# Hybrid transformer block: two gated FFNs around an SSD and attention mixer

A Trainium2 kernel in Tile, and a series of changes to it. Each change is traced through the code, then its result is given.

Activations stay in SBUF as `x`, and each weight matmul in `mm3` and `run` goes as three F32R products of high and low parts made on ScalarE and VectorE. Weights arrive as jobs in `ws.jobs`: `get` splits jobs in list order up to `ws.look` ahead and issues later loads once they come within their lead, on `nc.sync` or as accumulating DMAs on `nc.gpsimd`. "raw" tiles have four slots, and `ws.raws` holds a load back until the job four entries earlier has been split. In each FFN, "P" units multiply weight combinations with activation combinations that `XCombos` builds partly from `self.xw`, gated results go into the `h_tiles` tiles, and "D" steps multiply those with the down weights block by block. Each tag has a fixed number of slots, a tile gets its slot at its first write, and the slot is freed after the last access.

## The inputs

The reference program's inputs, by name, type and shape:

~~~text
x: float32 [1, 512, 1024]
ffn1_norm: float32 [1, 1024]
ffn1_w_gate: float32 [1, 1024, 2816]
ffn1_w_up: float32 [1, 1024, 2816]
ffn1_w_down: float32 [1, 2816, 1024]
mix_norm: float32 [1, 1024]
w_in: float32 [1, 1024, 4112]
conv_w: float32 [1, 4, 1536]
conv_b: float32 [1, 1536]
dt_bias: float32 [1, 16]
a_log: float32 [1, 16]
d_skip: float32 [1, 16]
ssd_norm: float32 [1, 1024]
rel_bias: float32 [1, 8, 513]
w_out: float32 [1, 1536, 1024]
ffn2_norm: float32 [1, 1024]
ffn2_w_gate: float32 [1, 1024, 2816]
ffn2_w_up: float32 [1, 1024, 2816]
ffn2_w_down: float32 [1, 2816, 1024]
final_norm: float32 [1024]
~~~

## The kernel

This version passes the check below. Parts that the changes do not touch are left out, as marked.

~~~python
from contextlib import ExitStack
import concourse.bass as bass
import concourse.tile as tile
from concourse import mybir
from concourse._compat import with_exitstack
from concourse.masks import make_identity
F32 = mybir.dt.float32
F32R = mybir.dt.float32r
I32 = mybir.dt.int32
AF = mybir.ActivationFunctionType
ALU = mybir.AluOpType
P = 128
SEQ = 512
D = 1024
KD = D // P
DFF = 2816
NF = DFF // P
EPS = 1e-5
NH = 16
HD = 64
AH = 8
NC = SEQ // P
NEG = -3.0e38
FILL1 = ['v', 'z0', 'z1', 'z2', 'z3', 'q0', 'z4', 'z5', 'z6', 'z7', 'q1']
FILL2 = ['q2', 'q3']
RATE1, RATE2, NPRE = 72, 48, 8
NL = 3
C_F1, C_MIX, C_F2, C_FIN, C_SSD = 0, 8, 16, 24, 32
C_CW, C_CB, C_DS, C_DTB, C_AL = 40, 88, 100, 108, 124
NPAR = 140
@with_exitstack
def hybrid_block(ctx: ExitStack, tc, xT, par, wgu1, wd1, win, wdt, wv, wo, rbt, wgu2, wd2, out):
    nc = tc.nc
    V, S, G, T = nc.vector, nc.scalar, nc.gpsimd, nc.tensor
    pool = ctx.enter_context(tc.tile_pool(name="sb", bufs=1))
    psp = ctx.enter_context(tc.tile_pool(name="ps", bufs=1, space=bass.MemoryType.PSUM))
    uid = [0]
    def sb(tag, shape, dt=F32, bufs=1):
        uid[0] += 1
        return pool.tile(shape, dt, tag=tag, name=f"{tag}_{uid[0]}", bufs=bufs)
    def mmps():
        uid[0] += 1
        return psp.tile([P, SEQ], F32, tag="mm", name=f"mm_{uid[0]}", bufs=3)
    def aux():
        uid[0] += 1
        return psp.tile([P, SEQ], F32, tag="aux", name=f"aux_{uid[0]}", bufs=5)
    def f(ap):
        return ap.bitcast(F32)
    pt = sb("par", [P, NPAR])
    x = sb("x", [P, KD, SEQ])
    S.dma_start(out=pt, in_=par)
    ones = sb("ones", [P, P])
    G.memset(ones, 1.0)
    ident = sb("ident", [P, P])
    make_identity(nc, ident)
    warm = aux()
    for n in range(10):
        T.matmul(warm[:, 0:P], lhsT=ones, rhs=ones, start=True, stop=True)
    onesr = sb("onesr", [P, P], F32R)
    S.copy(out=onesr, in_=ones)
    dtw = sb("dtw", [P, KD, 16])
    tri = sb("tri", [P, P])
    cst = sb("s48", [P, 3, P], F32R)
    gt, onl = cst[:, 0], cst[:, 1:3]
    G.affine_select(out=tri, in_=ones, pattern=[[1, P]], base=0, channel_multiplier=-1,
                    compare_op=ALU.is_ge, fill=0.0)
    gtf = sb("fa", [P, P], bufs=3)
    G.affine_select(out=gtf, in_=ones, pattern=[[-1, P]], base=-1, channel_multiplier=1,
                    compare_op=ALU.is_ge, fill=0.0)
    S.copy(out=gt, in_=gtf)
    onf = sb("fs", [P, 2, P], bufs=2)
    G.memset(onf, 0.0)
    G.memset(onf[:, 0, 0:HD], 1.0)
    G.memset(onf[:, 1, HD:P], 1.0)
    S.copy(out=onl, in_=onf)
    def load(dram, n, c):
        raw = sb("raw", [P, n, c], bufs=4)
        nc.sync.dma_start(out=raw, in_=dram)
        return raw
    def wsplit(src):
        hi = sb("whi", list(src.shape), F32R, bufs=4)
        S.copy(out=hi, in_=src)
        lo = sb("wlo", list(src.shape), F32R, bufs=4)
        V.tensor_tensor(out=lo, in0=src, in1=f(hi), op=ALU.subtract)
        return hi, lo
    class Job:
        def __init__(self, split, *moves):
            self.split, self.moves, self.parts, self.holds = split, list(moves), None, self
        def move(self, ahead, force=False):
            while self.moves and (force or ahead <= self.moves[0][0]):
                lead, after, fn = self.moves[0]
                if after == "raw":
                    after = ws.raws[-4] if len(ws.raws) > 3 else None
                    if not after or after.parts is not None:
                        ws.raws.append(self.holds)
                if after and after.parts is None:
                    assert not force
                    return
                fn()
                self.moves.pop(0)
    class Stream:
        def __init__(self):
            self.jobs, self.done, self.used, self.look, self.raws = [], 0, 0, 3, []
        def add(self, dram, n, c):
            sub = SEQ // c
            raw = []
            jobs = []
            for a in range(0, n, sub):
                moves = [(5, "raw", lambda: raw.append(load(dram, n, c)))] if a == 0 else []
                jobs.append(Job(lambda a=a: wsplit(raw[0][:, a:min(n, a + sub)]), *moves))
            jobs[0].holds = jobs[-1]
            self.jobs += jobs
        def get(self):
            i = self.used
            self.used += 1
            while self.done < min(len(self.jobs), i + 1 + self.look):
                job = self.jobs[self.done]
                job.move(0, True)
                job.parts = job.split()
                self.done += 1
            for n in range(self.done, min(len(self.jobs), i + 12)):
                self.jobs[n].move(n - i)
            return self.jobs[i].parts
    ws = Stream()
    def mm3(ps, sh, sl, mh, ml, start, stop, skip=False):
        T.matmul(ps, lhsT=sh, rhs=mh, start=start, stop=False, skip_group_check=skip)
        T.matmul(ps, lhsT=sh, rhs=ml, start=False, stop=False, skip_group_check=skip)
        T.matmul(ps, lhsT=sl, rhs=mh, start=False, stop=stop, skip_group_check=skip)
    def split_act(src, wcol, hi, lo):
        S.activation(out=hi, in_=src, func=AF.Copy, scale=wcol)
        V.scalar_tensor_tensor(out=lo, in0=src, scalar=wcol, in1=f(hi), op0=ALU.mult, op1=ALU.subtract)
    def add_squares(acc, src, first):
        if first:
            S.activation(out=acc, in_=src, func=AF.Square)
        else:
            sq = sb("fh", [P, SEQ], bufs=2)
            S.activation(out=sq, in_=src, func=AF.Square)
            V.tensor_tensor(out=acc, in0=acc, in1=sq, op=ALU.add)
# ... lines 139 to 153 left out
    def rstd_rows(ps, m, n):
        v = sb("rq_v", [P, m])
        V.tensor_scalar(out=v, in0=ps[:, 0:m], scalar1=1.0 / n, scalar2=EPS, op0=ALU.mult, op1=ALU.add)
        return rsqrt_tiny(v, m)
    def rstd_begin(acc, n):
        ps = aux()
        for t in range(NC):
            T.matmul(ps[:, t:t + 1], lhsT=acc[:, t * P:(t + 1) * P], rhs=ones[:, 0:1], start=True, stop=True)
        r = rstd_rows(ps, NC, n)
        return diag_parts(r, NC, sb("s51", [P, NC, P], F32R), sb("acc", [P, NC, P], F32R)), r
    def diag_parts(r, n, dh, dl):
        W3 = [P, n, P]
        rh = sb("rq_h", [P, n], F32R)
        V.tensor_copy(out=rh, in_=r)
        rl = sb("rq_t", [P, n])
        V.tensor_tensor(out=rl, in0=r, in1=f(rh), op=ALU.subtract)
        for d, c in ((dh, f(rh)), (dl, rl)):
            V.tensor_tensor(out=d, in0=ident.unsqueeze(1).broadcast_to(W3), in1=c.unsqueeze(2).broadcast_to(W3),
                            op=ALU.mult)
        return dh, dl
    def spread(ps, dg):
        for n, d in enumerate(dg):
            T.matmul(ps, lhsT=onesr, rhs=d.rearrange("p a b -> p (a b)"), start=(n == 0), stop=(n == 1))
    def rstd_end(dg):
        pb = aux()
        spread(pb, dg)
        rs = sb("rstd", [P, SEQ], bufs=2)
        S.copy(out=rs, in_=pb)
        return rs
    def xw_pair(k):
        t = sb(f"xw{k}", [P, 2, SEQ], F32R)
        return t[:, 0], t[:, 1]
    def xw_tiles():
        p = [xw_pair(k) for k in range(KD)]
        return [hi for hi, _ in p], [lo for _, lo in p]
    wide = {}
    GROUPS = {22: 8, 36: 4, 40: 4, 44: 4, 52: 4}
    def group(i):
        for g, n in GROUPS.items():
            if g <= i < g + n:
                return g
        return None
    def wide_tile(g, dt=F32R):
        if g not in wide or wide[g][0] != dt:
            wide[g] = dt, sb(f"s{g}", [P, GROUPS[g], SEQ], dt)
        return wide[g][1]
    def slot(i, shape=None, dt=F32R):
        g = group(i)
        if g is not None:
            t = wide_tile(g, dt)[:, i - g]
            if shape:
                t = t[:, 0:shape[1] * shape[2]].rearrange("p (a b) -> p a b", a=shape[1])
            return t
        return sb(f"s{i}", shape or [P, SEQ], dt)
    def xw_slot(k):
        return lambda: xw_pair(k)
    HS = SEQ // 2
    LO, HI = slice(0, HS), slice(HS, SEQ)
    ND = NF // 2
    HSLOT = (36, 44, 22, 26)
    BLOCKS = ((0, 4), (4, 8), (8, 11))
    turn = [0]
    def usplit(src):
        i = turn[0] % 4
        turn[0] += 1
        hi = sb(f"xw{2 * i}", list(src.shape), F32R)
        S.copy(out=hi, in_=src)
        lo = sb(f"xw{2 * i + 1}", list(src.shape), F32R)
        V.tensor_tensor(out=lo, in0=src, in1=f(hi), op=ALU.subtract)
        return hi, lo
    def program(plain, n_last):
        if plain == 1:
            out = [("A11", 0), ("A21", 0), ("A12", 0), ("P1", 1), ("P5", 1), ("A22", 0), ("P6", 1), ("P2", 1), ("P7", 1)]
        else:
            out = [(a, d) for d in range(plain) for a in ("A11", "A21", "A12", "A22")]
            out += [(p, plain) for p in ("P5", "P1", "P6", "P2", "P7")]
        out = [("P", p, d) for p, d in out]
        for d in range(plain + 1, ND):
            out += [("P", p, e) for p, e in (("P5", d), ("P1", d), ("P3", d - 1), ("P4", d - 1), ("P6", d), ("P2", d),
                                             ("P7", d))]
            for n in range(2):
                if d == BLOCKS[n][1]:
                    out += [("D", n, o, c) for o in range(KD) for c in range(2)]
        out += [("D", 2, 0, 0), ("P", "P3", ND - 1), ("P", "P4", ND - 1), ("D", 2, 1, 0), ("D", 2, 0, 1), ("D", 2, 1, 1)]
        return out + [("D", 2, o, c) for o in range(2, KD - n_last) for c in range(2)]
    def ffn_weights(wgu, wd, plain, n_last=0):
        bufs, jobs = {}, {}
        def view(d):
            if d not in bufs:
                t = wide_tile((40, 52)[d // 2 % 2], F32)[:, 2 * (d % 2):2 * (d % 2) + 2]
                bufs[d] = t.rearrange("p a (k c) -> p a k c", c=P)
            return bufs[d]
        def whole(key, src):
            def go():
                bufs[key] = sb("raw", [P, 2, 4, P], bufs=4)
                nc.sync.dma_start(out=bufs[key], in_=src)
            return go
        def first(d):
            return lambda: nc.sync.dma_start(out=view(d), in_=wgu[d, 2])
        def more(get, src):
            return lambda: G.dma_start(out=get(), in_=src, accum_op=ALU.add)
        for step in program(plain, n_last):
            if step[0] == "P":
                p, d = step[1:]
                sum_ = lambda d=d: view(d)
                A = wgu[d]
                if p[0] == "A":
                    n = ("A11", "A12", "A21", "A22").index(p)
                    j = Job(lambda k=(p, d): usplit(bufs[k]), (6, "raw", whole((p, d), A[n])))
                elif p == "P1":
                    j = Job(lambda d=d: usplit(bufs["g", d]), (6, "raw", whole(("g", d), A[0])))
                elif p == "P2":
                    j = Job(lambda d=d: usplit(bufs["g2", d]), (5, "raw", whole(("g2", d), A[1])))
                elif p == "P4":
                    j = Job(lambda d=d: usplit(bufs["u2", d]), (5, "raw", whole(("u2", d), A[3])))
                elif p == "P5":
                    j = Job(lambda d=d: usplit(view(d)), (9, jobs.get(("P3", d - 4)), first(d)),
                            (7, None, more(sum_, A[3])))
                elif p == "P6":
                    j = Job(lambda d=d: usplit(view(d)), (6, jobs["P5", d], more(sum_, A[0])))
                elif p == "P7":
                    j = Job(lambda d=d: usplit(bufs["g", d]), (6, jobs["P1", d], more(lambda d=d: bufs["g", d], A[2])))
                else:
                    j = Job(lambda d=d: usplit(view(d)), (6, jobs["P6", d], more(sum_, A[1])))
                jobs[p, d] = j
                if p == "P7":
                    jobs["P1", d].holds = j
                ws.jobs.append(j)
            else:
                n, o, c = step[1:]
                if c == 0:
                    a, b = 2 * BLOCKS[n][0], 2 * BLOCKS[n][1]
                    at = len(ws.jobs)
                    ws.add(wd[o, :, a:b, :], b - a, P)
                    late = ws.jobs.pop() if (n, o) in ((2, 0), (2, 1)) else None
                    if late:
                        jobs["late", o] = late
                elif ("late", o) in jobs and n == 2:
                    ws.jobs.append(jobs["late", o])
    class XCombos:
        def __init__(self, wcol):
            self.wcol = wcol
            it = iter(list(range(4, 22)) + list(range(30, 36)))
            two = lambda: (slot(next(it)), slot(next(it)))
            self.b1, self.b2, self.t23 = [[two() for _ in range(4)] for _ in range(3)]
            self.xw = wide_tile(22, F32)
        def half(self, t, j):
            return [p[:, (j % 2) * HS:(j % 2 + 1) * HS] for p in t[j // 2]]
        def col(self, k):
            return pt[:, self.wcol + k:self.wcol + k + 1]
        def base(self, src, k):
            split_act(src, self.col(k), *(self.b1 + self.b2)[k])
        def weigh(self, src, k):
            if k < 4:
                S.activation(out=self.xw[:, k], in_=src, func=AF.Copy, scale=self.col(k))
            else:
                V.tensor_scalar(out=self.xw[:, k], in0=src, scalar1=self.col(k), scalar2=None, op0=ALU.mult)
        def sum1(self):
            x1 = self.xw[:, 0:4]
            V.tensor_tensor(out=x1[:, :, LO], in0=x1[:, :, LO], in1=x1[:, :, HI], op=ALU.subtract)
        def sums23(self):
            x1, x2 = self.xw[:, 0:4], self.xw[:, 4:8]
            V.tensor_tensor(out=x1[:, :, HI], in0=x2[:, :, HI], in1=x1[:, :, HI], op=ALU.subtract)
            V.scalar_tensor_tensor(out=x2[:, :, HI], in0=x2[:, :, HI], scalar=-1.0, in1=x1[:, :, LO], op0=ALU.mult,
                                   op1=ALU.subtract)
        def sum4(self):
            x2 = self.xw[:, 4:8]
            V.scalar_tensor_tensor(out=x2[:, :, LO], in0=x2[:, :, HI], scalar=-1.0, in1=x2[:, :, LO], op0=ALU.mult,
                                   op1=ALU.subtract)
        def split(self, d, src):
            S.copy(out=d[0], in_=src)
            V.tensor_tensor(out=d[1], in0=src, in1=f(d[0]), op=ALU.subtract)
        def parts1(self):
            for k in range(4):
                self.split([p[:, HI] for p in self.b1[k]], self.xw[:, k, LO])
        def two(self, dst):
            return [p.rearrange("p (a b) -> p a b", a=2) for p in dst]
        def parts23(self, k):
            self.split(self.two(self.t23[k]), self.xw[:, k::4, HI])
        def parts4(self):
            self.t4 = [(slot(2 * i), slot(2 * i + 1)) for i in range(2)]
            for i in range(2):
                self.split(self.two(self.t4[i]), self.xw[:, 4 + 2 * i:6 + 2 * i, LO])
        def moving(self, p, k):
            if p == "P4":
                return self.half(self.t4, k)
            if p[0] == "A":
                return (self.b1, self.b2)[p in ("A12", "A22")][k]
            t, h = {"P1": (self.b1, LO), "P5": (self.b1, HI), "P2": (self.b2, LO), "P3": (self.b2, HI),
                    "P6": (self.t23, HI), "P7": (self.t23, LO)}[p]
            return [a[:, h] for a in t[k]]
    def ffn(xc, n_plain, early, after, last=None, n_last=0):
        st = {}
        hh, hl = {}, {}
        rs = []
        early = early(rs)
        def h_tiles(d):
            q = HSLOT[d % 4]
            th, tl = [wide_tile(group(q))[:, i - group(q):i - group(q) + 2] for i in (q, q + 2)]
            for j in range(2):
                hh[2 * d + j], hl[2 * d + j] = th[:, j], tl[:, j]
            return th, tl
        def plain(p, d):
            if p == "A11":
                st["A1", d] = [mmps(), aux() if d else mmps()]
            elif p == "A21":
                st["A2", d] = [mmps(), mmps()] if d else [aux(), aux()]
            wh, wl = ws.get()
            for k in range(4):
                for j in range(2):
                    mm3(st["A" + p[1], d][j], wh[:, j, k], wl[:, j, k], *xc.moving(p, k), p[2] == "1" and k == 0,
                        p[2] == "2" and k == 3)
# ... lines 366 to 378 left out
        def run(p, d):
            if d not in st:
                st[d] = dict(X=mmps(), L=aux(), H=aux(), c=slot(49 + 2 * (d % 2), None, F32))
            e = st[d]
            wh, wl = ws.get()
            ps = e[{"P2": "L", "P5": "H", "P3": "H"}.get(p, "X")]
            for j in range(2):
                for k in range(4):
                    mh, ml = xc.moving(p, k)
                    for n, (sw, m) in enumerate(((wh, mh), (wh, ml), (wl, mh))):
                        T.matmul(ps[:, j * HS:(j + 1) * HS], lhsT=sw[:, j, k], rhs=m,
                                 start=(p in ("P1", "P2", "P5") and j == 0 and k == 0 and n == 0),
                                 stop=(k == 3 and n == 2), skip_group_check=True)
            if p == "P1":
                e["a"] = sb("fa", [P, SEQ], bufs=3)
                S.copy(out=e["a"], in_=ps)
            elif p == "P6":
                e["b"] = sb("fu", [P, SEQ], bufs=2)
                S.copy(out=e["b"], in_=ps)
            elif p == "P7":
                S.copy(out=e["c"], in_=ps)
                V.tensor_tensor(out=e["a"], in0=e["L"], in1=e["a"], op=ALU.add)
                V.tensor_tensor(out=e["c"], in0=e["H"], in1=e["c"], op=ALU.add)
            elif p == "P3":
                V.tensor_tensor(out=e["b"], in0=e["H"], in1=e["b"], op=ALU.add)
                e["s"] = []
                for t, h in (("a", LO), ("b", HI)):
# ... lines 406 to 410 left out
                    V.tensor_tensor(out=s3, in0=s3, in1=rs[1][:, h].unsqueeze(1).broadcast_to([P, 2, HS]), op=ALU.mult)
                    e["s"].append(s)
            elif p == "P4":
                th, tl = h_tiles(d)
# ... lines 415 to 421 left out
        def add(o, ps):
            V.tensor_tensor(out=x[:, o], in0=x[:, o], in1=ps, op=ALU.add)
        pss = {}
        for i, step in enumerate(program(n_plain, n_last)):
            if step[0] == "P":
                if step[1][0] == "A":
                    plain(*step[1:])
                else:
                    run(*step[1:])
                done = next(early, None)
                if done is not None:
                    plain_end(done)
                continue
            n, o, c = step[1:]
            if c == 0:
                pss[o] = mmps()
            a, b = 2 * BLOCKS[n][0], 2 * BLOCKS[n][1]
            wh, wl = ws.get()
            for k in range(a + 4 * c, min(a + 4 * c + 4, b)):
                mm3(pss[o], wh[:, (k - a) % 4], wl[:, (k - a) % 4], hh[k], hl[k], k == a, k == b - 1)
            if c == 1:
                add(o, pss[o])
                if n == 2:
                    after(o)
        if last:
            a, b = 2 * BLOCKS[2][0], 2 * BLOCKS[2][1]
            last([hh[k] for k in range(a, b)], [hl[k] for k in range(a, b)])
    x2, accs = [], []
    def after1(o):
        if o == 0:
            x2.extend(xw_tiles())
            accs.append(sb("acc", [P, SEQ]))
        split_act(x[:, o], pt[:, C_MIX + o:C_MIX + o + 1], x2[0][o], x2[1][o])
        add_squares(accs[0], x[:, o], o == 0)
    ffn_weights(wgu1, wd1, 2)
    raw0 = sb("raw", [P, 2, 4, P], bufs=4)
    ws.raws.append(ws.jobs[0])
    for n in range(2):
        nc.sync.dma_start(out=x[:, 2 * n], in_=xT[:, 2 * n])
        nc.sync.dma_start(out=raw0[:, :, 2 * n:2 * n + 2], in_=wgu1[0, 0, :, :, 2 * n:2 * n + 2])
        nc.sync.dma_start(out=x[:, 2 * n + 1], in_=xT[:, 2 * n + 1])
    ws.jobs[1].move(0, True)
    nc.sync.dma_start(out=x[:, 4:6], in_=xT[:, 4:6])
    ws.jobs[2].move(0, True)
    nc.sync.dma_start(out=x[:, 6:8], in_=xT[:, 6:8])
    S.dma_start(out=dtw, in_=wdt)
    dwb = sb("s50", [P, 2, KD, 32], F32R)
    dw, dw0 = dwb[:, 0], dwb[:, 1]
    G.memset(f(dw0), 0.0)
    xc1 = XCombos(C_F1)
    def first_unit():
        turn[0] = 1
        hi, lo = [sb(f"xw{i}", [P, 2, 4, P], F32R) for i in range(2)]
        for n in range(2):
            xc1.base(x[:, 2 * n], 2 * n)
            k = slice(2 * n, 2 * n + 2)
            S.copy(out=hi[:, :, k], in_=raw0[:, :, k])
            V.tensor_tensor(out=lo[:, :, k], in0=raw0[:, :, k], in1=f(hi[:, :, k]), op=ALU.subtract)
            xc1.base(x[:, 2 * n + 1], 2 * n + 1)
        return hi, lo
    ws.jobs[0].split, ws.jobs[0].moves = first_unit, []
    def rstd_both(rs, dg):
        pb = aux()
        spread(pb, dg)
        for scale in (1.0, -0.5):
            r = sb("rstd", [P, SEQ], bufs=2)
            S.activation(out=r, in_=pb, func=AF.Copy, scale=scale)
            rs.append(r)
    def early1(rs):
        for k in range(4, 8):
            xc1.base(x[:, k], k)
        yield
        acc = sb("acc", [P, SEQ])
        for k in range(KD):
            add_squares(acc, x[:, k], k == 0)
        ws.look = 2
        yield
        dg, _ = rstd_begin(acc, D)
        ws.look = 3
        yield
        rstd_both(rs, dg)
        yield 0
        for k in range(KD):
            xc1.weigh(x[:, k], k)
        yield
# ... lines 507 to 521 left out
        yield
    ws.look = 1
    ffn(xc1, 2, early1, after1)
    xh, xl = x2
    ZT, XT, BT, CT, QT, KT = 0, 8, 16, 18, 20, 24
# ... lines 527 to 529 left out
    for t in FILL1 + FILL2:
        order += ['v'] if t == 'v' else [ZT + int(t[1])] if t[0] == 'z' else [QT + int(t[1]), KT + int(t[1])]
    for t in order:
        if t == 'v':
            for i in range(4):
                ws.add(wv[:, 2 * i:2 * i + 2, :], 2, SEQ)
        else:
            ws.add(win[t], KD, P)
    for o in range(KD):
        ws.add(wo[o, :, 0:8, :], 8, P)
    for o in range(0, KD, 2):
        ws.add(wo[o:o + 2, :, 8:12, :].rearrange("o p k c -> p o k c"), 2, 4 * P)
    def proj_gen(ah, al, done):
        ps = mmps()
        for k in range(KD):
            if k % 4 == 0:
                wh, wl = ws.get()
            mm3(ps, wh[:, k % 4], wl[:, k % 4], ah[k], al[k], k == 0, k == KD - 1)
            if k % 2 == 1 and k < KD - 1:
                yield
        done(ps)
        yield
    def conv(ci, dst, ps):
        u = sb("fa", [P, SEQ], bufs=3)
        V.tensor_tensor(out=u, in0=ps, in1=rs, op=ALU.mult)
        y = sb("fs", [P, SEQ], bufs=2)
        def cw(j):
            return pt[:, C_CW + 12 * j + ci:C_CW + 12 * j + ci + 1]
        S.activation(out=y, in_=u, func=AF.Identity, scale=cw(3), bias=pt[:, C_CB + ci:C_CB + ci + 1])
        for j in (2, 1, 0):
            d = 3 - j
            V.scalar_tensor_tensor(out=y[:, d:SEQ], in0=u[:, 0:SEQ - d], scalar=cw(j), in1=y[:, d:SEQ],
                                   op0=ALU.mult, op1=ALU.add)
        S.activation(out=dst, in_=y, func=AF.Silu)
    bf, cf, btk, cbm = [], [], [], []
    def bc(g):
        tiles = [slot(8 + 4 * g + i, None, F32) for i in range(2)]
        gens = [proj_gen(xh, xl, lambda ps, i=i: conv(8 + 2 * i + g, tiles[i], ps)) for i in range(2)]
        for i in (0, 0, 0, 1, 1, 1, 0, 1):
            next(gens[i], None)
            yield
        bf.append(tiles[0])
        cf.append(tiles[1])
    def bc_products(g):
        pa = aux()
# ... lines 575 to 577 left out
        S.copy(out=th.rearrange("p c n -> p (c n)"), in_=pa[:, 0:384])
        btk.append(th)
        pa = aux()
        for c in range(NC):
# ... lines 582 to 584 left out
        V.tensor_tensor(out=t, in0=pa.rearrange("p (c l) -> p c l", c=NC),
                        in1=tri.unsqueeze(1).broadcast_to([P, NC, P]), op=ALU.mult)
        cbm.append(t)
    Y = [slot(i, None, F32) for i in range(8)]
    def gate(i, ps):
        a = sb("fa", [P, SEQ], bufs=3)
        V.tensor_tensor(out=a, in0=ps, in1=rs, op=ALU.mult)
        z = sb("fs", [P, SEQ], bufs=2)
        S.activation(out=z, in_=a, func=AF.Silu)
        V.tensor_tensor(out=Y[i], in0=Y[i], in1=z, op=ALU.mult)
        add_squares(acc3, Y[i], i == 0)
    prev = [None, None]
    def ssd_decay(st):
        g, c = st["g"], st["c"]
        st["r"] = []
        for q in range(2):
            h0 = 8 * g + 4 * q
            for src, tag in ((dah, "fu"), (dal, "fh")):
                r = sb(tag, [P, 4, P], F32R, bufs=2)
                G.tensor_tensor(out=r, in0=f(src[:, c, h0:h0 + 4]).unsqueeze(2).broadcast_to([P, 4, P]),
                                in1=tri.unsqueeze(1).broadcast_to([P, 4, P]), op=ALU.mult)
                st["r"].append(r)
    def ssd_in(st):
        g, c = st["g"], st["c"]
# ... lines 609 to 620 left out
    def ssd_mask(st):
# ... lines 622 to 624 left out
        for q in range(2):
# ... lines 626 to 629 left out
            E = slot(40 + q, None, F32)
# ... lines 631 to 635 left out
            V.tensor_tensor(out=m.rearrange("p (h l) -> p h l", h=4), in0=E4,
                            in1=cbm[g][:, c].unsqueeze(1).broadcast_to([P, 4, P]), op=ALU.mult)
            st["m"].append(m)
        if c < NC - 1:
            dd = slot(38 + c % 2, None, F32)
# ... lines 641 to 675 left out
    def ssd_state(st):
# ... lines 677 to 683 left out
        if c == 0:
            S.copy(out=nw, in_=pst)
        else:
            V.tensor_tensor(out=nw.rearrange("p (h d) -> p h d", h=8), in0=prev[g].rearrange("p (h d) -> p h d", h=8),
                            in1=cd[:, c, heads].unsqueeze(2).broadcast_to([P, 8, HD]), op=ALU.mult)
# ... lines 689 to 691 left out
    def do_v():
        vps = [mmps(), mmps(), mmps(), aux()]
        for k in range(KD):
            wh, wl = ws.get()
            for t in range(4):
                ts_ = slice(t * P, (t + 1) * P)
# ... lines 698 to 700 left out
        for t in range(4):
# ... lines 702 to 706 left out
            V.tensor_tensor(out=vt[:, :, 1:3], in0=a4, in1=f(vt[:, :, 0::3]), op=ALU.subtract)
            vs.append(vt)
        yield
    qk = [[], [], [], []]
    def do_qk(j, n, ps):
# ... lines 712 to 715 left out
        if n == 0:
# ... lines 717 to 720 left out
            qk[j] += t
        else:
            t = [slot(i) for i in sl[2:]] + [slot(52 + j)]
            hi = sb("fs", [P, SEQ], F32R, bufs=2)
# ... lines 725 to 731 left out
    def qk_gen(j):
        for n in range(2):
            yield from proj_gen(xh, xl, lambda ps: do_qk(j, n, ps))
    def fill_by(names):
        for t in names:
            if t == 'v':
                yield from do_v()
            elif t[0] == 'z':
                yield from proj_gen(xh, xl, lambda ps: gate(int(t[1]), ps))
            else:
                yield from qk_gen(int(t[1]))
    def fill1():
        yield from bc(1)
        for i in range(4, 8):
            yield from proj_gen(xh, xl, lambda ps: conv(i, Y[i], ps))
        yield from fill_by(FILL1)
    class Filler:
        def __init__(self, gen, total, slots):
            self.gen, self.rate, self.due = gen, total / slots, 0.0
        def __call__(self):
            self.due += self.rate
            while self.due >= 0.5:
                self.due -= 1.0
                next(self.gen, None)
# ... lines 756 to 829 left out
    for n in range(8):
        nxt = steps[n + 1] if n < 7 else None
        if n == 3:
            bc_products(1)
# ... lines 834 to 847 left out
    def bias_tile(hd):
        traw = sb("fu", [P, SEQ], bufs=2)
        S.dma_start(out=traw, in_=rbt[hd])
        tb = sb("fh", [P, SEQ], bufs=2)
        G.tensor_scalar(out=tb, in0=traw, scalar1=-1.0, scalar2=None, op0=ALU.mult)
        G.memset(tb[0:HD, SEQ - HD:SEQ], -NEG)
        return tb
    def att_scores(st):
# ... lines 856 to 865 left out
        V.tensor_tensor_reduce(out=sc[:, 0:w], in0=psx[:, 0:w], in1=st["tb"][:, SEQ - w:SEQ], scale=1.0,
                               scalar=3.0e38, op0=ALU.add, op1=ALU.min, accum_out=mn)
        pr = slot(20 + i % 2, None, F32) if i > 1 else sb("fs", [P, SEQ], bufs=2)
        sm = sb("sm", [P, 1], bufs=4)
        S.activation(out=pr[:, 0:w], in_=sc[:, 0:w], func=AF.Exp, scale=-1.0, bias=mn, accum_out=sm)
# ... lines 871 to 874 left out
    def att_transpose(st):
# ... lines 876 to 880 left out
        for n, (t, src) in enumerate(((wide_tile(36), None), (wide_tile(40), wide_tile(36)))):
            d = t[:, 0:i + 1, i * P:(i + 1) * P]
            p3 = pp[:, 0:w].rearrange("p (a b) -> p a b", b=P)
            if n == 0:
                S.copy(out=d, in_=p3)
            else:
                V.tensor_tensor(out=d, in0=p3, in1=f(src[:, 0:i + 1, i * P:(i + 1) * P]), op=ALU.subtract)
    def att_values(hd):
# ... lines 889 to 891 left out
        if e == 0:
            a = (44, 46, 0, 2)[j]
            ath.append(slot(a))
            atl.append(slot(a + 1))
        po = aux()
        todo = [(0, pth)] + [(kt, p) for kt in range(1, NC) for p in (pth, ptl)] + [(0, ptl)]
        for n, (kt, p) in enumerate(todo):
            v2 = vs[kt][:, j, 2 * e:2 * e + 2].rearrange("p c d -> p (c d)")
            T.matmul(po[:, kt * P:SEQ], lhsT=v2, rhs=p[:, kt, kt * P:SEQ], start=(n == 0), stop=(n == len(todo) - 1))
        t = sb("fu", [P, SEQ], bufs=2)
        S.copy(out=t[rows], in_=po[other])
# ... lines 903 to 905 left out
    def fill2():
        dg, _ = rstd_begin(acc3, D)
        gh, gl = [], []
        total = 8 * len(FILL2)
        for n, _ in enumerate(fill_by(FILL2)):
            if n == total - 1 - KD // 2 - NPRE:
                rs3 = rstd_end(dg)
            for i in range(max(0, 2 * (n - total + KD // 2)), 2 * (n - total + KD // 2 + 1)):
                hi, lo = xw_slot(i)()
                split_act(Y[i], pt[:, C_SSD + i:C_SSD + i + 1], hi, lo)
                gh.append(hi)
                gl.append(lo)
            yield
        def done(o, ps):
            t = sb("fa", [P, SEQ], bufs=3)
            V.tensor_tensor(out=t, in0=ps, in1=rs3, op=ALU.mult)
            V.tensor_tensor(out=x[:, o], in0=x[:, o], in1=t, op=ALU.add)
        for o in range(KD):
            yield from proj_gen(gh, gl, lambda ps: done(o, ps))
    steps = [dict(hd=hd, i=i) for hd in range(AH) for i in (3, 2, 1, 0)]
    fill = Filler(fill2(), RATE2, 2 * len(steps))
    LAG, VLAG = 2, 1
    for n in range(len(steps) + LAG + VLAG):
        if n < len(steps):
            st = steps[n]
            st["tb"] = bias_tile(st["hd"]) if st["i"] == 3 else steps[n - 1]["tb"]
            att_scores(st)
        m = n - LAG - VLAG
        if m >= 0 and steps[m]["i"] == 0:
            att_values(steps[m]["hd"])
        m = n - LAG
        if 0 <= m < len(steps):
            att_transpose(steps[m])
            fill()
# ... lines 940 to 943 left out
    xc3 = XCombos(C_F2)
    accs.append(sb("acc", [P, SEQ]))
    for o in range(KD):
        wh, wl = ws.get()
        ps = mmps()
        for k in range(4):
# ... lines 950 to 973 left out
    def after2(o):
        if o == 0:
            accs.append(sb("acc", [P, SEQ]))
        add_squares(accs[2], x[:, o], o == 0)
        S.activation(out=x[:, o], in_=x[:, o], func=AF.Copy, scale=pt[:, C_FIN + o:C_FIN + o + 1])
        if o == 0:
            S.activation(out=sb("rq_o0", [P, 1]), in_=ones[:, 0:1], func=AF.Sqrt)
    def last2(hh, hl):
        n_k = len(hh)
        a = 2 * BLOCKS[2][0]
        wt = []
        for n, o in enumerate(range(KD - NL, KD)):
            raw = load(wd2[o, :, a:a + n_k, :], n_k, P)
            hi, lo = [sb(f"xw{i}", [P, n_k, P], F32R) for i in (2 * n, 2 * n + 1)]
            S.copy(out=hi, in_=raw)
            V.tensor_tensor(out=lo, in0=raw, in1=f(hi), op=ALU.subtract)
            wt.append((hi, lo))
        H = SEQ // 2
        sq = sb("fh", [P, SEQ], bufs=2)
        for half in range(2):
# ... lines 994 to 1029 left out
            for k0, k1 in ((0, 3), (3, 6), (6, 8)):
                V.tensor_tensor(out=x[:, k0:k1, ts_], in0=x[:, k0:k1, ts_],
                                in1=pb[:, 0:H].unsqueeze(1).broadcast_to([P, k1 - k0, H]), op=ALU.mult)
                (nc.sync if k0 != 3 else S).dma_start(out=out[:, k0:k1, ts_], in_=x[:, k0:k1, ts_])
    ffn(xc3, 1, early2, after2, last=last2, n_last=NL)
def _layout(i):
    import numpy as np
    g = {k: np.asarray(v) for k, v in i.items()}
    a = {}
    def tiles(w):
        K, M = w.shape
        return np.ascontiguousarray(w.reshape(K // P, P, M // P, P).transpose(2, 1, 0, 3))
    def cols(v):
        return v.reshape(-1, P).T
    a["xT"] = np.ascontiguousarray(g["x"][0].T.reshape(KD, P, SEQ).transpose(1, 0, 2))
    rep = lambda v: np.broadcast_to(v[None, :], (P, v.shape[0]))
    a["par"] = np.ascontiguousarray(np.concatenate(
        [cols(g["ffn1_norm"][0]), cols(g["mix_norm"][0]), cols(g["ffn2_norm"][0]), cols(g["final_norm"]),
# ... lines 1048 to 1052 left out
             for w in ("gate", "up")], axis=1))
        a[f"wd{n}"] = tiles(g[f"ffn{n}_w_down"][0])
    w = g["w_in"][0]
    a["win"] = tiles(np.concatenate([w[:, 0:2560], w[:, 2576:3600]], axis=1))
    a["wdt"] = np.ascontiguousarray(w[:, 2560:2576].reshape(KD, P, 16).transpose(1, 0, 2))
    a["wv"] = np.ascontiguousarray(w[:, 3600:4112].reshape(KD, P, SEQ).transpose(1, 0, 2))
    a["wo"] = tiles(g["w_out"][0])
    rel = np.clip(np.arange(P)[:, None] + 384 - np.arange(SEQ)[None, :], -256, 256) + 256
    a["rbt"] = np.ascontiguousarray(g["rel_bias"][0][:, rel])
    return a
_ORDER = ["xT", "par", "wgu1", "wd1", "win", "wdt", "wv", "wo", "rbt", "wgu2", "wd2"]
def kernel(**inputs):
    import numpy as _np
    import concourse.bacc as _bacc
    import concourse.tile as _tile
    from concourse import mybir as _mybir
    from concourse.bass_utils import run_bass_kernel_spmd as _run
    arrays = _layout(inputs)
    nc = _bacc.Bacc("TRN2", target_bir_lowering=False, num_devices=1, dynamic_dma_scratch_size=1024)
    args = [nc.dram_tensor(n, arrays[n].shape, _mybir.dt.from_np(arrays[n].dtype), kind="ExternalInput").ap()
            for n in _ORDER]
    args.append(nc.dram_tensor("outT", (P, KD, SEQ), F32, kind="ExternalOutput").ap())
    with _tile.TileContext(nc) as tc:
        hybrid_block(tc, *args)
    r = _run(nc, [arrays], core_ids=[0])
    got = _np.asarray(r.results[0]["outT"])
    return _np.ascontiguousarray(got.transpose(2, 1, 0).reshape(1, SEQ, D))
~~~

## The check

Each version is built for the chip and then run in the instruction-level simulator with its race detector on. The run must end, and the outputs must be finite and agree with the reference within bounds. A version can fail by a data race (a PSUM bank conflict among them), a semaphore race, a deadlock, NaN or inf, wrong values, a read of memory that it has not written, or a refusal by the build. The simulator fills memory that was never written with NaN and refuses most reads of bytes that still belong to an earlier tile. Tile gives a tile its slot at its first write; tiles of one tag take their slots in the order in which the code first writes them, while other ready work may be reordered; a deadlock over slots is found when the kernel is built.

## Change 1, to the kernel above

~~~diff
--- before.py
+++ after.py
@@ -276,8 +276,6 @@
                 else:
                     j = Job(lambda d=d: usplit(view(d)), (6, jobs["P6", d], more(sum_, A[1])))
                 jobs[p, d] = j
-                if p == "P7":
-                    jobs["P1", d].holds = j
                 ws.jobs.append(j)
             else:
                 n, o, c = step[1:]
~~~

The change drops the assignment that made P7's job the holder of the "raw" tile loaded for P1, so `holds` stays at P1's own job. Two things are to be checked: whether every load into the slot of `bufs["g", d]` is issued after P7's accumulating DMA and `usplit`, and whether nothing that P7 needs stands behind that load on the `nc.sync` queue.

Let t be the index of P7 of unit d in `ws.jobs`. In the regular run the "raw" tile of `bufs["g", d]` is followed by those of P4 of d-1, P2 of d, P1 of d+1 and P4 of d; with `bufs=4` the last can be the first to need its slot. It sits at t+4 with lead 5, so `get` reaches it at i = t-1, after splitting up to job i+`ws.look`; a look of 1 already covers t. After units 4, 8 and 10 the fourth follower sits at t+3 and is reached at i = t-2. A look of 1 then leaves P7 unsplit, but its DMA, lead 6, has been issued. The load may be written before `usplit`, yet its tile gets a slot only after the last access of the earlier tile that held it.

P7 accumulates through `G.dma_start` and needs "xw" slots freed by earlier jobs. Their `nc.sync` DMAs are "raw" loads, earlier in the tag's order, and `first(d)`, whose lead 9 exceeds 5 and 6. All stand ahead of the load, so it waits without stopping P7.

Verdict: it passes the check.

Result: the version passed the check.

## Change 2, to the kernel above

~~~diff
--- before.py
+++ after.py
@@ -210,7 +210,7 @@
     HS = SEQ // 2
     LO, HI = slice(0, HS), slice(HS, SEQ)
     ND = NF // 2
-    HSLOT = (36, 44, 22, 26)
+    HSLOT = (22, 26, 36, 44)
     BLOCKS = ((0, 4), (4, 8), (8, 11))
     turn = [0]
     def usplit(src):
~~~

The change reorders `HSLOT` so that `h_tiles` uses the two halves of group 22 first and groups 36 and 44 after them. Two things are to be checked: whether the last use of `xc.xw` in tag "s22" precedes the first write of an `h_tiles` tile there, and whether each `HSLOT` entry's `hh` and `hl` are read by their "D" steps before being rewritten.

`XCombos.__init__` calls `wide_tile(22, F32)` for `self.xw`, which writes nothing; the first writes are in `weigh`, and `early1` runs `weigh` only after `yield 0`. That 0 goes to `plain_end(done)` first. Unit 0's `hh` and `hl` belong there, since `run` calls `h_tiles` only from unit 2 on. `HSLOT[0]` is now 22, and F32R differs from the stored F32, so `wide_tile` makes a second tile of tag "s22". It is written before `self.xw` and takes the tag's one slot.

The slot cannot be freed before the last read of `hh[0]`, by the "D" steps of block 0 for o = 0 to 7. Tag "mm" has three slots, so `pss[3]` needs one of the first three sums closed at k = 7, past `hh[4]` of unit 2. `hh[4]` needs P6 of unit 2, whose operand `self.t23` is split by `parts23` from `self.xw`. `self.xw` waits for the slot: the circle is closed.

Reuse within `HSLOT` is in order: block 0 is read after P7 of unit 4, and P4 of unit 4 follows in the next unit.

Verdict: it deadlocks.

Result: the version deadlocked.

~~~text
DeadlockException: Deadlock detected!
Tile s50_859_5088 (needed by I-5092, InstMemset from kernel.py::727) is waiting for a slot of tag 's50' of pool 'sb' (bufs=1); all of that tag's slots are held by s50_15_110.
Tile s48_919_5378 (needed by I-5381, InstMemset from kernel.py::727) is waiting for a slot of tag 's48' of pool 'sb' (bufs=1); all of that tag's slots are held by s48_9_86.
Tile s52_860_5089 (needed by I-5096, InstMemset from kernel.py::727) is waiting for a slot of tag 's52' of pool 'sb' (bufs=1); all of that tag's slots are held by s52_50_163.
Tile s22_40_136 (needed by I-415, InstActivation from kernel.py::308) is waiting for a slot of tag 's22' of pool 'sb' (bufs=1); all of that tag's slots are held by s22_94_365.
[cut]
~~~

## Change 3, on top of change 1

~~~diff
--- before.py
+++ after.py
@@ -453,7 +453,6 @@
         add_squares(accs[0], x[:, o], o == 0)
     ffn_weights(wgu1, wd1, 2)
     raw0 = sb("raw", [P, 2, 4, P], bufs=4)
-    ws.raws.append(ws.jobs[0])
     for n in range(2):
         nc.sync.dma_start(out=x[:, 2 * n], in_=xT[:, 2 * n])
         nc.sync.dma_start(out=raw0[:, :, 2 * n:2 * n + 2], in_=wgu1[0, 0, :, :, 2 * n:2 * n + 2])
~~~

The change removes the line that entered `ws.jobs[0]`, the reader of `raw0`, into `ws.raws` before the first loads. Two things are to be checked: whether the load that takes the slot of `raw0` is issued after `first_unit` has read `raw0`, and whether `ws.raws[-4]` names, for every later load, the job that last uses the slot's earlier tile.

`raw0` is the first tile written in tag "raw", and job 0 has no moves. Jobs 1 and 2 load through `move(0, True)`, jobs 3 and 4 at lead 6, so with `bufs=4` job 4 takes the slot of `raw0`. `ws.look = 1` stands before `ffn`; the first `get`, i = 0, therefore splits jobs 0 and 1 before its `for` starts at n = 2. `first_unit` and its reads of `raw0` are thus written before job 4's load, although `len(ws.raws)` is 3 there and `after` is `None`. The slot passes on when those reads have ended.

After job 4 the list is jobs 1 to 4, so job 5 is gated by job 1, whose tile had job 5's slot, and each entry moves one on. For `ws.add` the entry is `jobs[-1]`, the last user. Only P1's entry is not the last user, as P7 splits that tile too. The load taking that slot belongs to a job after P7, and the `nc.sync` DMAs feeding the jobs up to P7, "raw" loads and `first(d)` at lead 9, stand ahead of it. It waits while P7 finishes.

Verdict: it passes the check.

Result: the version passed the check.

## Change 4, on top of change 3

~~~diff
--- before.py
+++ after.py
@@ -85,14 +85,10 @@
         return hi, lo
     class Job:
         def __init__(self, split, *moves):
-            self.split, self.moves, self.parts, self.holds = split, list(moves), None, self
+            self.split, self.moves, self.parts = split, list(moves), None
         def move(self, ahead, force=False):
             while self.moves and (force or ahead <= self.moves[0][0]):
                 lead, after, fn = self.moves[0]
-                if after == "raw":
-                    after = ws.raws[-4] if len(ws.raws) > 3 else None
-                    if not after or after.parts is not None:
-                        ws.raws.append(self.holds)
                 if after and after.parts is None:
                     assert not force
                     return
@@ -100,15 +96,14 @@
                 self.moves.pop(0)
     class Stream:
         def __init__(self):
-            self.jobs, self.done, self.used, self.look, self.raws = [], 0, 0, 3, []
+            self.jobs, self.done, self.used, self.look = [], 0, 0, 3
         def add(self, dram, n, c):
             sub = SEQ // c
             raw = []
             jobs = []
             for a in range(0, n, sub):
-                moves = [(5, "raw", lambda: raw.append(load(dram, n, c)))] if a == 0 else []
+                moves = [(5, None, lambda: raw.append(load(dram, n, c)))] if a == 0 else []
                 jobs.append(Job(lambda a=a: wsplit(raw[0][:, a:min(n, a + sub)]), *moves))
-            jobs[0].holds = jobs[-1]
             self.jobs += jobs
         def get(self):
             i = self.used
@@ -210,7 +205,7 @@
     HS = SEQ // 2
     LO, HI = slice(0, HS), slice(HS, SEQ)
     ND = NF // 2
-    HSLOT = (36, 44, 22, 26)
+    HSLOT = (22, 26, 36, 44)
     BLOCKS = ((0, 4), (4, 8), (8, 11))
     turn = [0]
     def usplit(src):
@@ -259,13 +254,13 @@
                 A = wgu[d]
                 if p[0] == "A":
                     n = ("A11", "A12", "A21", "A22").index(p)
-                    j = Job(lambda k=(p, d): usplit(bufs[k]), (6, "raw", whole((p, d), A[n])))
+                    j = Job(lambda k=(p, d): usplit(bufs[k]), (6, None, whole((p, d), A[n])))
                 elif p == "P1":
-                    j = Job(lambda d=d: usplit(bufs["g", d]), (6, "raw", whole(("g", d), A[0])))
+                    j = Job(lambda d=d: usplit(bufs["g", d]), (6, None, whole(("g", d), A[0])))
                 elif p == "P2":
-                    j = Job(lambda d=d: usplit(bufs["g2", d]), (5, "raw", whole(("g2", d), A[1])))
+                    j = Job(lambda d=d: usplit(bufs["g2", d]), (5, None, whole(("g2", d), A[1])))
                 elif p == "P4":
-                    j = Job(lambda d=d: usplit(bufs["u2", d]), (5, "raw", whole(("u2", d), A[3])))
+                    j = Job(lambda d=d: usplit(bufs["u2", d]), (5, None, whole(("u2", d), A[3])))
                 elif p == "P5":
                     j = Job(lambda d=d: usplit(view(d)), (9, jobs.get(("P3", d - 4)), first(d)),
                             (7, None, more(sum_, A[3])))
@@ -476,7 +471,7 @@
             V.tensor_tensor(out=lo[:, :, k], in0=raw0[:, :, k], in1=f(hi[:, :, k]), op=ALU.subtract)
             xc1.base(x[:, 2 * n + 1], 2 * n + 1)
         return hi, lo
-    ws.jobs[0].split, ws.jobs[0].moves = first_unit, []
+    ws.jobs[0] = Job(first_unit)
     def rstd_both(rs, dg):
         pb = aux()
         spread(pb, dg)
~~~

The change removes the `raws`/`holds` gating so that "raw" loads depend on their lead alone, reorders `HSLOT`, and makes `ws.jobs[0]` a new `Job`. Two things are to be checked: whether each "raw" load can wait for its slot on `nc.sync` without blocking what frees it, and whether `plain_end` writes tag "s22" only after the last use of `xc.xw`.

A "raw" load now carries `None` and is issued at lead 5 or 6, in list order; with `bufs=4` a slot is free for it once the tiles four or more loads back are released. The last users of those tiles stand earlier in `ws.jobs` than the loader: job 2 for job 6, P7 of unit d for P4 of unit d. What these users need from `nc.sync`, their own loads and `first(d)` at lead 9, has been issued ahead, and accumulations go through `G.dma_start`. A waiting load blocks nothing that frees its slot. `Job(first_unit)` likewise has no moves.

`self.xw` is made by `wide_tile(22, F32)` but first written in `weigh`, after `early1` has passed `yield 0` to `plain_end(done)`. Unit 0 gets its pair there, with `HSLOT[0]` equal to 22 and dtype F32R: a second "s22" tile, written first, in a tag of one slot. Its readers include block 0's "D" steps, eight sums over three "mm" slots, so the fourth needs an earlier one closed through `hh[4]`. `hh[4]` needs P6 of unit 2, which reads `self.t23`, split from `self.xw`. `self.xw` waits for the slot that these readers hold, so neither side can proceed.

Verdict: it deadlocks.

Result: the version deadlocked.

~~~text
DeadlockException: Deadlock detected!
Tile s50_859_5088 (needed by I-5092, InstMemset from kernel.py::719) is waiting for a slot of tag 's50' of pool 'sb' (bufs=1); all of that tag's slots are held by s50_15_110.
Tile s48_919_5378 (needed by I-5381, InstMemset from kernel.py::719) is waiting for a slot of tag 's48' of pool 'sb' (bufs=1); all of that tag's slots are held by s48_9_86.
Tile s52_860_5089 (needed by I-5096, InstMemset from kernel.py::719) is waiting for a slot of tag 's52' of pool 'sb' (bufs=1); all of that tag's slots are held by s52_51_165.
Tile s22_40_136 (needed by I-415, InstActivation from kernel.py::301) is waiting for a slot of tag 's22' of pool 'sb' (bufs=1); all of that tag's slots are held by s22_94_365.
[cut]
~~~
